# A change to a kernel

A Trainium2 kernel in Tile for eight cores. Each change is traced through the code before it is run; then its result is given, and at the end why.

## The inputs

From the reference program:

~~~python
D_MODEL = 1024
BATCH = 1
SEQ = 512
DEPTH = 1
CHUNK = 64
GMLP_BLOCK = 128
GMLP_WIDTH = D_MODEL
GMLP_GROUPS = 8
GMLP_GROUP_DIM = GMLP_WIDTH // GMLP_GROUPS
MLSTM_HEADS = 4
MLSTM_HEAD_DIM = 256
MLSTM_WIDTH = MLSTM_HEADS * MLSTM_HEAD_DIM
CONV_K = 4
FFN_DIM = 4 * D_MODEL
EPS = 1e-6
OFF_U = 0
OFF_V = OFF_U + GMLP_WIDTH
OFF_Q = OFF_V + GMLP_WIDTH
OFF_K = OFF_Q + MLSTM_WIDTH
OFF_MV = OFF_K + MLSTM_WIDTH
OFF_O = OFF_MV + MLSTM_WIDTH
OFF_I = OFF_O + MLSTM_WIDTH
OFF_F = OFF_I + MLSTM_HEADS
OFF_GA = OFF_F + MLSTM_HEADS
OFF_GB = OFF_GA + D_MODEL
IN_COLS = OFF_GB + D_MODEL
kernel_name = "hybrid_gmlp_mlstm_adaln_block"
_first_inputs = setup_float32
_narrow_inputs = setup_float32
~~~

The reference program's inputs, by name, type and shape, before any split over the cores:

~~~text
x: bfloat16 [1, 512, 1024]
c: bfloat16 [1, 1024]
w_ada: bfloat16 [1, 1024, 6144]
b_ada: bfloat16 [1, 6144]
norm1_g: bfloat16 [1, 1024]
w_in: bfloat16 [1, 1024, 8200]
conv_w: bfloat16 [1, 4, 2048]
conv_b: bfloat16 [1, 2048]
mlstm_gate_b: bfloat16 [1, 2, 4]
gmlp_ln_g: bfloat16 [1, 1024]
gmlp_ln_b: bfloat16 [1, 1024]
gmlp_ws: bfloat16 [1, 8, 128, 128]
gmlp_bs: bfloat16 [1, 8, 128]
mlstm_hn_g: bfloat16 [1, 1024]
w_out: bfloat16 [1, 1024, 1024]
norm2_g: bfloat16 [1, 1024]
w_ff1: bfloat16 [1, 1024, 4096]
w_ff2: bfloat16 [1, 4096, 1024]
final_g: bfloat16 [1024]
~~~

## The kernel

This version passes the check below.

~~~python
import math
import numpy as np
import concourse.bass as bass
from concourse import mybir
from concourse.libnrt import (
    TRN2_NUM_CORES_PER_NODE,
    PhysicalAddress,
    get_dma_mask_from_physical,
    logical_to_physical_core_id,
)
AF = mybir.ActivationFunctionType
OP = mybir.AluOpType
AX = mybir.AxisListType
BF = mybir.dt.bfloat16
F32 = mybir.dt.float32
G8 = [list(range(8))]
EPS = 1e-6
NODE = TRN2_NUM_CORES_PER_NODE
def input_shard_spec():
    ax = ("core_a", "core_b", "hbm")
    return {
        "x": (None, ax, None),
        "c": (None, ax),
        "w_ada": (None, ax, None),
        "gmlp_ln_g": (None, ax),
        "gmlp_ln_b": (None, ax),
        "mlstm_hn_g": (None, ax),
        "norm2_g": (None, ax),
        "final_g": (ax,),
        "gmlp_ws": (None, ax, None, None),
        "gmlp_bs": (None, ax, None),
        "w_out": (None, None, ax),
        "w_ff1": (None, None, ax),
        "w_ff2": (None, None, ax),
    }
def kernel(tc, ins, outs):
    nc = tc.nc
    ET = mybir.EngineType
    with (
        tc.sbuf_pool(name="sb", bufs=1) as sb,
        tc.psum_pool(name="ps", bufs=6) as psp,
        tc.psum_pool(name="psl", bufs=1) as psl,
        tc.manual_schedule(engines={ET.PE, ET.Activation, ET.DVE, ET.Pool, ET.SP}),
    ):
        emit(tc, nc, sb, psp, psl, ins, outs[0])
def emit(tc, nc, sb, psp, psl, ins, out):
    V_, S_, P_, G_ = nc.vector, nc.scalar, nc.tensor, nc.gpsimd
    def tile(shape, dt, name):
        return sb.tile(shape, dt, name=name)
    def psf():
        return psp.tile([128, 512], F32, name="pf", tag="ps")
    def psb():
        return psp.tile([128, 1024], BF, name="pb", tag="ps")
    post, lanes, link = [], [], {}
    def spread(*pairs):
        sem = lanes.pop(0)
        inc = 0
        for d, s in pairs:
            inc += post[0].remote_dma_broadcast_einops(d, s, remote_sem=sem, repeat="R p f -> S p R f")
        return sem, inc, [d for d, _ in pairs]
    def scatter(dst, src):
        sem = lanes.pop(0)
        inc = post[0].remote_dma_broadcast_einops(dst, src, remote_sem=sem, rearrange="R p S f -> S p R f")
        return sem, inc, [dst]
    def pair_send(dst, src):
        sem = lanes.pop(0)
        for arm in tc.SwitchCoreId([mybir.EngineType.Pool], n=4 * NODE):
            r = arm.logical % 8
            peer = arm.logical - r + (r ^ 1)
            phys = logical_to_physical_core_id(peer % NODE, arm.node_id_4, trn_type="TRN2")
            pa = PhysicalAddress.from_phys(phys)
            mask = get_dma_mask_from_physical(arm.pa.phys, phys)
            post[0].remote_dma(dst, src, remote_sem=sem, pid=pa.pnc, routing_id=pa.rid, dma_engine_mask=mask)
            n = bin(mask).count("1")
        return sem, n, [dst]
    def arrive(*key):
        sem, inc, outs_ = link.pop(key)
        post[0].wait_inc(sem, inc, acquire=outs_)
    def after(inst, prev):
        tc.add_manual_dep(inst.ins, prev.ins.name, mybir.DependencyInfo(mybir.DependencyClass.Sync, mybir.DependencyReason.DATA), reason="pace loads")
    tab = np.zeros((8, 20), np.float32)
    for r in range(8):
        tab[r, r] = 1.0
        tab[r, 8 + r // 2] = 1.0
        tab[r, 12 + (r // 2) * 2] = 0.5
        tab[r, 12 + (r // 2) * 2 + 1] = 0.5
    dtab = nc.inline_tensor(tab, name="seltab")
    crow = tile([1, 128], BF, "crow")
    pk1 = tile([48, 128], BF, "pk1")
    pkn = tile([8, 128], BF, "pkn")
    pk3 = tile([4, 128], BF, "pk3")
    gb8 = tile([128, 8], BF, "gb8")
    wsn = tile([128, 128], BF, "wsn")
    brow = tile([1, 128], BF, "brow")
    bsrow = tile([1, 128], BF, "bsrow")
    xt = tile([64, 1024], BF, "xt")
    dma, adma, gdma = nc.sync.dma_start, nc.scalar.dma_start, nc.gpsimd.dma_start
    nhalf = tile([128, 4], F32, "nhalf")
    V_.memset(nhalf[:], -0.5)
    dummy = tile([128, 4], F32, "dummy")
    def preload(func):
        S_.activation(dummy[:], nhalf[:], func, scale=-1.0)
    mod1 = tile([128, 8, 16], F32, "mod1")
    xg = [tile([128, 8, 256], BF, f"xg{h}") for h in range(2)]
    xoT = tile([128, 8, 64], BF, "xoT")
    other = [tile([128, 2, 256], BF, f"other{c}") for c in range(2)]
    sta = [tile([128, 8, 8], F32, f"sta{c}") for c in range(2)]
    mod2 = tile([128, 8, 32], F32, "mod2")
    mgall = [tile([128, 8, 256], BF, f"ma{c}") for c in range(2)]
    hall = [tile([128, 8, 256], BF, f"hall{c}") for c in range(2)]
    hsall = [tile([128, 8, 2], F32, f"hsall{c}") for c in range(2)]
    gfa = [[tile([128, 8, 256], BF, f"gfa{c}{f}") for f in range(4)] for c in range(2)]
    oa = {b: tile([128, 8, 128], BF, f"oa{b}") for b in (2, 3)}
    osa = {b: tile([128, 8, 1], F32, f"osa{b}") for b in (2, 3)}
    oa01 = tile([128, 8, 256], BF, "oa01")
    osa01 = tile([128, 8, 2], F32, "osa01")
    landing = [mod1, xoT, mod2, oa01, osa01] + xg + other + sta + mgall + hall + hsall + gfa[0] + gfa[1] + [d[b] for d in (oa, osa) for b in (2, 3)]
    whole = tc.collective(replica_groups=G8, shared_outs=[x[:] for x in landing], sems=23)
    cc = whole.__enter__()
    lanes.extend(cc.sems)
    post.append(cc)
    xos = tile([128, 8, 64], BF, "xos")
    preload(AF.Tanh)
    dma(out=xt[:], in_=ins["x"][0])
    wada1 = tile([128, 2048], BF, "wada1")
    dma(out=wada1[:], in_=ins["w_ada"][0][:, 0:2048])
    pid = nc.sync.partition_id()
    adma(out=crow[:], in_=ins["c"][:, :])
    adma(out=pk1[:], in_=ins["b_ada"][0].rearrange("(k p) -> k p", p=128))
    win_v = ins["w_in"][0].rearrange("(k p) n -> p k n", p=128)
    sel = tile([128, 20], F32, "sel")
    pkc = tile([10, 128], BF, "pkc")
    wg8 = tile([128, 8, 8], BF, "wg8")
    wcol = {}
    def colw(nm, off):
        w = tile([128, 8, 128], BF, f"w_{nm}")
        wcol[nm] = w
        return w[:], win_v[:, :, bass.ds(pid * 128 + off, 128)]
    wqo, wqi = colw("q", 2048)
    dma(out=wqo, in_=wqi)
    wko, wki = colw("k", 3072)
    adma(out=wg8[:], in_=win_v[:, :, 6144:6152])
    dma(out=sel[:], in_=dtab[bass.ds(pid, 1), :].to_broadcast([128, 20]))
    dma(out=pkc[0:8, :], in_=ins["conv_w"][0].rearrange("j (a n) -> j a n", a=2)[:, :, bass.ds(pid * 128, 128)])
    dma(out=pkc[8:10, :], in_=ins["conv_b"][0].rearrange("(a n) -> a n", a=2)[:, bass.ds(pid * 128, 128)])
    dma(out=wko[:, 0:4, :], in_=wki[:, 0:4, :])
    identf = tile([128, 128], F32, "identf")
    G_.memset(identf[:], 1.0)
    G_.affine_select(out=identf[:], in_=identf[:], compare_op=OP.is_equal, fill=0.0, base=0, pattern=[[-1, 128]], channel_multiplier=1)
    gdma(out=pkn[:], in_=ins["norm1_g"][0].rearrange("(k p) -> k p", p=128))
    gdma(out=gb8[:], in_=ins["mlstm_gate_b"][:, :, :].rearrange("a b c -> a (b c)").to_broadcast([128, 8]))
    triu = tile([128, 128], F32, "triu")
    G_.memset(triu[:], 1.0)
    G_.affine_select(out=triu[:], in_=triu[:], compare_op=OP.is_ge, fill=0.0, base=0, pattern=[[1, 128]], channel_multiplier=-1)
    maskb = tile([128, 128], F32, "maskb")
    G_.memset(maskb[:], 0.0)
    G_.affine_select(out=maskb[:], in_=maskb[:], compare_op=OP.is_ge, fill=1e30, base=0, pattern=[[1, 128]], channel_multiplier=-1)
    zerob = tile([128, 512], BF, "zerob")
    V_.memset(zerob[:], 0.0)
    ident = tile([128, 128], BF, "ident")
    V_.tensor_copy(ident[:], identf[:])
    zeros = tile([128, 512], F32, "zeros")
    V_.memset(zeros[:], 0.0)
    onesf = tile([128, 128], F32, "onesf")
    V_.memset(onesf[:], 1.0)
    onesb = tile([128, 1], BF, "onesb")
    V_.memset(onesb[:], 1.0)
    epsc = tile([128, 1], F32, "epsc")
    V_.memset(epsc[:], EPS)
    halfc = tile([128, 1], F32, "halfc")
    V_.memset(halfc[:], 0.5)
    onesr = tile([1, 128], BF, "onesr")
    V_.memset(onesr[:], 1.0)
    ln64 = tile([128, 1], F32, "ln64")
    V_.memset(ln64[:], math.log(64.0))
    halo = tile([128, 2, 515], BF, "halo")
    V_.memset(halo[:, :, 0:3], 0.0)
    epsD = [tile([128, 4], F32, f"epsD{c}") for c in range(2)]
    for c in range(2):
        V_.memset(epsD[c][:], EPS)
    spx = tile([128, 4], F32, "spx")
    V_.memset(spx[:, 0:1], 0.0)
    selw = tile([128, 8, 8], F32, "selw")
    V_.memset(selw[:, 0:4, :], 0.125)
    pw = psl.tile([128, 512], F32, name="pw")
    pnum = psl.tile([128, 512], F32, name="pnum")
    used = [192]
    def misc(n):
        a = used[0]
        used[0] += n
        return pw[:, a:a + n]
    def warm(n, w=192):
        for _ in range(n):
            P_.matmul(pnum[:, 0:w], zerob[:, 0:128], zerob[:, 0:w], start=True, stop=True)
    pp = misc(67)
    P_.matmul(pp[:, 0:1], crow[:, :], ident[0:1, 0:1], start=True, stop=True)
    cf = tile([128, 1], F32, "cf")
    ct = tile([128, 1], F32, "ct")
    cact = tile([128, 1], BF, "cact")
    ssq = tile([64, 2], F32, "ssq")
    rst = tile([64, 1], F32, "rst")
    junk = tile([64, 512], BF, "junk")
    junk2 = tile([64, 512], BF, "junk2")
    xs = tile([64, 1024], BF, "xs")
    xst = [tile([128, 256], BF, f"xst{h}") for h in range(2)]
    pxT = psb()
    v1 = tile([128, 56], F32, "v1")
    vC = tile([128, 10], F32, "vC")
    cbh = tile([128, 2], F32, "cbh")
    m1s = tile([128, 16], F32, "m1s")
    m1 = tile([128, 16], F32, "m1")
    A1 = tile([128, 8], F32, "A1")
    xn = [tile([128, 512], BF, f"xn{k}") for k in range(8)]
    order = [0, 1, 3, 2, 4, 5, 7, 6]
    def xn_h(h):
        for k in order[4 * h:4 * h + 4]:
            src = xg[h][:, :, (k % 4) * 64:(k % 4) * 64 + 64]
            dst = xn[k][:].rearrange("p (r t) -> p r t", t=64)
            if k in (3, 7):
                S_.activation(dst, src, AF.Identity, bias=m1[:, k:k + 1], scale=A1[:, k:k + 1])
            else:
                V_.tensor_scalar(dst, src, A1[:, k:k + 1], m1[:, k:k + 1], op0=OP.mult, op1=OP.add)
    def proj(nm, p_, js=range(8)):
        s = slice(0, 512)
        for j in js:
            k = order[j]
            P_.matmul(p_[:, s], wcol[nm][:, k, :], xn[k][:, s], start=(j == 0), stop=(j == 7))
    sqh = tile([128, 4], F32, "sqh")
    def halves(b, i):
        dsq(junk2[:, 0:512], xt[b][:, 0:512], sqh[:, i:i + 1])
        S_.activation(junk[:, 0:512], xt[b][:, 512:1024], AF.Square, accum_out=sqh[:, i + 1:i + 2])
    def halves_add(b, i):
        V_.tensor_tensor(ssq[:, b:b + 1], sqh[:, i:i + 1], sqh[:, i + 1:i + 2], op=OP.add)
    V_.scalar_tensor_tensor(junk2[:], in0=xt[:, 0:512], scalar=1.0, in1=xt[:, 0:512], op0=OP.mult, op1=OP.mult, accum_out=ssq[:, 0:1])
    S_.activation(ct[:], pp[:, 0:1], AF.Tanh, scale=0.5)
    S_.activation(junk[:], xt[:, 512:1024], AF.Square, accum_out=ssq[:, 1:2])
    V_.tensor_scalar(cf[:], pp[:, 0:1], 0.5, None, op0=OP.mult)
    V_.tensor_scalar(rst[:], ssq[:, 0:1], ssq[:, 1:2], 1024 * EPS, op0=OP.add, op1=OP.add)
    G_.tensor_tensor(rst[:], rst[:], nhalf[0:64, 0:1], op=OP.pow)
    V_.scalar_tensor_tensor(cact[:], in0=ct[:], scalar=1.0, in1=cf[:], op0=OP.add, op1=OP.mult)
    V_.tensor_scalar(xs[:], xt[:], rst[:, 0:1], 32.0, op0=OP.mult, op1=OP.mult)
    preload(AF.Softplus)
    pm = misc(16)
    warm(9)
    for j in range(16):
        P_.matmul(pm[:, j:j + 1], wada1[:, j * 128:(j + 1) * 128], cact[:, 0:1], start=True, stop=True)
    P_.matmul(pp[:, 1:49], pk1[:, :], ident[0:48, 0:48], start=True, stop=True)
    V_.tensor_copy(v1[:, 0:48], pp[:, 1:49])
    for k in range(8):
        P_.transpose(pxT[:, k * 64:(k + 1) * 64], xs[:, k * 128:(k + 1) * 128], ident[0:64, 0:64])
    i_m1s = V_.scalar_tensor_tensor(m1s[:], in0=v1[:, 0:16], scalar=0.125, in1=pm, op0=OP.mult, op1=OP.add)
    link["m", 1] = spread((mod1[:], m1s[:]))
    for h in range(2):
        i_xst = V_.tensor_copy(xst[h][:], pxT[:, h * 256:(h + 1) * 256])
        link["x", h] = spread((xg[h][:], xst[h][:]))
    after(dma(out=wko[:, 4:8, :], in_=wki[:, 4:8, :]), i_xst)
    P_.matmul(pp[:, 49:57], pkn[:, :], ident[0:8, 0:8], start=True, stop=True)
    V_.tensor_copy(v1[:, 48:56], pp[:, 49:57])
    warm(4)
    P_.matmul(pp[:, 57:67], pkc[:, :], ident[0:10, 0:10], start=True, stop=True)
    V_.tensor_copy(vC[:], pp[:, 57:67])
    V_.tensor_scalar(cbh[:], vC[:, 8:10], 0.5, None, op0=OP.mult)
    pxo = psb()
    for k in range(8):
        P_.transpose(pxo[:, k * 64:(k + 1) * 64], xt[:, k * 128:(k + 1) * 128], ident[0:64, 0:64])
    S_.copy(xos[:].rearrange("p s t -> p (s t)"), pxo[:, 0:512])
    link["x", 2] = scatter(xoT[:], xos[:])
    warm(12)
    arrive("m", 1)
    arrive("x", 0)
    arrive("x", 1)
    arrive("x", 2)
    pq = psf()
    pk_ = psf()
    dg = tile([128, 8, 128], BF, "dg")
    V_.tensor_reduce(m1[:], mod1[:].rearrange("p r j -> p j r"), axis=AX.X, op=OP.add)
    V_.scalar_tensor_tensor(A1[:], in0=m1[:, 8:16], scalar=1.0, in1=v1[:, 48:56], op0=OP.add, op1=OP.mult)
    for a in range(2):
        for j in range(4):
            (V_, G_)[a].tensor_scalar(dg[:, a * 4 + j, :], ident[:], vC[:, j * 2 + a:j * 2 + a + 1], None, op0=OP.mult)
    wn = tile([128, 8, 256], BF, "wn")
    dma(out=wsn[:], in_=ins["gmlp_ws"][0, 0])
    dma(out=wn[:, :, 128:256], in_=win_v[:, :, bass.ds(pid * 128 + 4096, 128)])
    dma(out=wn[:, :, 0:128], in_=win_v[:, :, bass.ds(pid * 128 + 1024, 128)])
    gdma(out=brow[:], in_=ins["gmlp_ln_b"][:, :])
    gdma(out=bsrow[:], in_=ins["gmlp_bs"][0])
    for nm, off in (("ga", 6152), ("u", 0)):
        o_, i_ = colw(nm, off)
        dma(out=o_, in_=i_)
    adma(out=pk3[0:1, :], in_=ins["gmlp_ln_g"][:, :])
    adma(out=pk3[1:2, :], in_=ins["mlstm_hn_g"][:, :])
    adma(out=pk3[2:3, :], in_=ins["norm2_g"][:, :])
    adma(out=pk3[3:4, :], in_=ins["final_g"][:].unsqueeze(0))
    wada2 = tile([128, 4096], BF, "wada2")
    wgb, wo = colw("gb", 7176), colw("o", 5120)
    a2 = [(wada2[:, 2048 * q:2048 * q + 2048], ins["w_ada"][0][:, 2048 + 2048 * q:4096 + 2048 * q]) for q in range(2)]
    dma(out=a2[0][0], in_=a2[0][1])
    xn_h(0)
    wgt = tile([128, 16, 4], F32, "wgt")
    wg2 = tile([128, 16], BF, "wg2")
    V_.tensor_tensor(wgt[:], wg8[:].rearrange("p k (g h) -> p (k g) h", h=4), sel[:, 8:12].unsqueeze(1).to_broadcast([128, 16, 4]), op=OP.mult)
    with nc.allow_low_precision("one-hot selection, exact in bf16"):
        V_.tensor_reduce(wg2[:], wgt[:], axis=AX.X, op=OP.add)
    gbt = tile([128, 2, 4], F32, "gbt")
    gb2 = tile([128, 2], F32, "gb2")
    V_.tensor_tensor(gbt[:], gb8[:].rearrange("p (g h) -> p g h", h=4), sel[:, 8:12].unsqueeze(1).to_broadcast([128, 2, 4]), op=OP.mult)
    V_.tensor_reduce(gb2[:], gbt[:], axis=AX.X, op=OP.add)
    xn_h(1)
    V_.tensor_copy(selw[:, 4:8, :], sel[:, 12:20].unsqueeze(1).to_broadcast([128, 4, 8]))
    mine = [tile([128, 2, 256], BF, f"mine{c}") for c in range(2)]
    def conv(c):
        p_ = psf()
        t0 = c * 256
        for i in range(2):
            for j in range(4):
                P_.matmul(p_[:, i * 256:(i + 1) * 256], dg[:, i * 4 + j, :], halo[:, i, t0 + j:t0 + j + 256], start=(j == 0), stop=(j == 3))
        return p_
    ths = [[tile([128, 256], F32, f"th{c}{i}") for i in range(2)] for c in range(2)]
    def silu_act(c, p_):
        for i in range(2):
            S_.activation(ths[c][i][:], p_[:, i * 256:(i + 1) * 256], AF.Tanh, scale=0.5, bias=cbh[:, i:i + 1])
    def silu_dve(c, p_):
        for i in range(2):
            V_.tensor_scalar(ths[c][i][:], ths[c][i][:], 1.0, None, op0=OP.add)
        for i in range(2):
            last = V_.scalar_tensor_tensor(mine[c][:, i, :], in0=p_[:, i * 256:(i + 1) * 256], scalar=vC[:, 8 + i:9 + i], in1=ths[c][i][:], op0=OP.add, op1=OP.mult)
        link["e", c] = pair_send(other[c][:], mine[c][:])
        arrive("e", c)
        return last
    def load_after(inst, *pairs):
        for i, (o, src) in enumerate(pairs):
            d = dma(out=o, in_=src)
            if i == 0:
                after(d, inst)
    wout = tile([128, 8, 128], BF, "wout")
    wff1 = tile([128, 8, 512], BF, "wff1")
    wff1p = wff1[:].rearrange("p k (q f) -> p k f q", f=4)
    wc = tile([128, 8, 4, 128], BF, "wc")
    def wc_part(a, n):
        return wc[:, a:a + n, :, :].rearrange("q r f n -> q r (f n)"), ins["w_ff2"][0, a * 512:(a + n) * 512, :].rearrange("(r q f) n -> q r (f n)", q=128, f=4)
    pnat = [None, None]
    def nat(c, b):
        if b == 0:
            pnat[c] = psf()
        t0 = (2 * c + b) * 128
        for k in range(8):
            P_.matmul(pnat[c][:, b * 256:(b + 1) * 256], xn[k][:, t0:t0 + 128], wn[:, k, :], start=(k == 0), stop=(k == 7))
    Mb = tile([128, 512], BF, "Mb")
    dM = tile([128, 4, 128], F32, "dM")
    E = [tile([128, 512 - 128 * b], BF, f"E{b}") for b in range(4)]
    def dmask(c):
        V_.tensor_tensor(dM[:, 2 * c:2 * c + 2, :], Mb[:, c * 256:(c + 1) * 256].rearrange("p (b t) -> p b t", t=128), maskb[:].unsqueeze(1).to_broadcast([128, 2, 128]), op=OP.add)
    def expo(b, t0, t1, masked=False):
        src = dM[:, b, :] if masked else Mb[:, t0:t1]
        S_.activation(E[b][:, t0 - b * 128:t1 - b * 128], src, AF.Exp, scale=-1.0, bias=ac[:, b:b + 1])
    V = tile([128, 4, 129], BF, "V")
    V_.memset(V[:, :, 128:129], 1.0)
    def vcopy(c):
        S_.copy(V[:, 2 * c:2 * c + 2, 0:128], pnat[c][:].rearrange("p (b n) -> p b n", n=256)[:, :, 128:256])
    Mc = tile([128, 4], F32, "Mc")
    pmc = misc(4)
    def mcol(b):
        P_.matmul(pmc[:, b:b + 1], Mb[:, b * 128:(b + 1) * 128], ident[:, 0:1], start=True, stop=True)
    sm = tile([128, 4], F32, "sm")
    P = [tile([128, 512 - 128 * b], BF, f"P{b}") for b in range(4)]
    pend = {}
    def scores(c):
        t1 = (c + 1) * 256
        todo = []
        for b in range(2 * c + 2):
            t0 = max(b * 128, c * 256)
            todo.append((b, t0, t1 - t0))
        banks = []
        outs_ = []
        off = 512
        for b, t0, n in todo:
            if off + n > 512:
                banks.append(psf())
                off = 0
            s = banks[-1][:, off:off + n]
            off += n
            tt = t0 - c * 256
            P_.matmul(s, mine[b // 2][:, 1, (b % 2) * 128:(b % 2 + 1) * 128], mine[c][:, 0, tt:tt + n], start=True, stop=False)
            P_.matmul(s, other[b // 2][:, 1, (b % 2) * 128:(b % 2 + 1) * 128], other[c][:, 0, tt:tt + n], start=False, stop=True)
            outs_.append((b, t0, n, s))
        pend[c] = outs_
    def pmul_one(c, i):
        b, t0, n, s = pend[c][i]
        e0 = t0 - b * 128
        return V_.tensor_tensor(P[b][:, e0:e0 + n], s, E[b][:, e0:e0 + n], op=OP.mult)
    def pmul(c):
        for i in range(len(pend[c])):
            last = pmul_one(c, i)
        return last
    pn = [pnum[:, tb * 129:(tb + 1) * 129] for tb in range(3)] + [misc(129)]
    den = tile([128, 4], F32, "den")
    gvn = tile([128, 4, 128], BF, "gvn")
    st = [tile([128, 4, 2], F32, f"st{c}") for c in range(2)]
    bn = tile([128, 8, 6], F32, "bn")
    sq = tile([128, 2, 4], F32, "sqm")
    Dt = tile([128, 4], F32, "Dt")
    def nums(c):
        for b in range(2):
            tb = 2 * c + b
            for s in range(tb + 1):
                P_.matmul(pn[tb], P[s][:, (tb - s) * 128:(tb - s + 1) * 128], V[:, s, :], start=(s == 0), stop=(s == tb))
    def gelu_nat(c):
        S_.activation(gvn[:, 2 * c:2 * c + 2, :], pnat[c][:].rearrange("p (b n) -> p b n", n=256)[:, :, 0:128], AF.Gelu_apprx_tanh)
    def bnstat(c, src, kind, extra=None):
        for b in range(2):
            j = c * 4 + kind * 2 + b
            V_.bn_stats(bn[:, j, :], src(2 * c + b))
            if extra is not None:
                next(extra)
        for b in range(2):
            j = c * 4 + kind * 2 + b
            V_.bn_aggr(st[c][:, kind * 2 + b, :], bn[:, j, :])
            if extra is not None:
                next(extra, None)
    def stat_send(c, *more):
        V_.tensor_tensor(sq[:, c, :], st[c][:, :, 0], st[c][:, :, 0], op=OP.mult)
        done = V_.tensor_tensor(st[c][:, :, 1], st[c][:, :, 1], sq[:, c, :], op=OP.add)
        link["st", c] = spread((sta[c][:], st[c][:].rearrange("p b f -> p (b f)")), *more)
        return done
    def floors(c):
        d = den[:, 2 * c:2 * c + 2]
        D = Dt[:, 2 * c:2 * c + 2]
        for b in range(2):
            V_.tensor_copy(den[:, 2 * c + b:2 * c + b + 1], pn[2 * c + b][:, 128:129])
        yield
        V_.scalar_tensor_tensor(D, in0=d, scalar=-1.0, in1=sm[:, 2 * c:2 * c + 2], op0=OP.mult, op1=OP.max)
        yield
        V_.tensor_tensor(D, d, D, op=OP.max)
        yield
        V_.scalar_tensor_tensor(epsD[c][:, 2:4], in0=D, scalar=EPS, in1=D, op0=OP.mult, op1=OP.mult)
        yield
    red = [tile([128, 4, 2], F32, f"red{c}") for c in range(2)]
    rs = [tile([128, 4], F32, f"rs{c}") for c in range(2)]
    def stat_use(c):
        tm = tile([128, 8, 8], F32, f"tm{c}")
        first = V_.tensor_tensor(tm[:], sta[c][:].rearrange("p r f -> p f r"), selw[:], op=OP.mult)
        V_.tensor_reduce(red[c][:].rearrange("p b f -> p (b f)"), tm[:], axis=AX.X, op=OP.add)
        V_.tensor_tensor(rs[c][:], red[c][:, :, 0], red[c][:, :, 0], op=OP.mult)
        V_.tensor_tensor(rs[c][:], red[c][:, :, 1], rs[c][:], op=OP.subtract)
        V_.tensor_tensor(rs[c][:], rs[c][:], epsD[c][:], op=OP.add)
        G_.tensor_tensor(rs[c][:], rs[c][:], nhalf[:], op=OP.pow)
        return first
    acts = {}
    def gate(nm, c):
        t0 = c * 256
        p_ = psf()
        for k in range(8):
            P_.matmul(p_[:, 0:256], wcol[nm][:, k, :], xn[k][:, t0:t0 + 256], start=(k == 0), stop=(k == 7))
        a = tile([128, 256], BF, f"{nm}_a{c}")
        if nm == "u":
            S_.activation(a[:], p_[:, 0:256], AF.Gelu_apprx_tanh)
        else:
            S_.activation(a[:], p_[:, 0:256], AF.Tanh, scale=0.5)
        acts[nm, c] = a
    head_src = lambda tb: pn[tb][:, 0:128]
    gelu_src = lambda tb: gvn[:, tb, :]
    U1 = [None, None]
    UZ = [None, None]
    Gt = [None, None]
    def premerge_a(c):
        u1 = tile([128, 256], BF, f"U1{c}")
        S_.activation(u1[:], acts["ga", c][:], AF.Identity, bias=halfc[:, 0:1], scale=0.5)
        V_.tensor_tensor(u1[:], u1[:], acts["u", c][:], op=OP.mult)
        U1[c] = u1
    def premerge_b(c):
        gt = tile([128, 256], BF, f"Gt{c}")
        S_.activation(gt[:], acts["gb", c][:], AF.Identity, bias=v2h[:, 0:1], scale=v2h[:, 0:1])
        Gt[c] = gt
    vn = tile([128, 4, 128], BF, "vn")
    hn = tile([128, 4, 128], BF, "hn")
    mix = {}
    fin_m = {}
    def hv(c):
        for b in range(2):
            tb = 2 * c + b
            V_.tensor_scalar(vn[:, tb, :], gvn[:, tb, :], red[c][:, b, 0:1], rs[c][:, b:b + 1], op0=OP.subtract, op1=OP.mult)
        for b in range(2):
            tb = 2 * c + b
            last = V_.tensor_scalar(hn[:, tb, :], pn[tb][:, 0:128], red[c][:, 2 + b, 0:1], rs[c][:, 2 + b:3 + b], op0=OP.subtract, op1=OP.mult)
        return last
    def mixalloc(c):
        mix[c] = psb(), psf()
    def mixtr(c):
        phT, pmix = mix[c]
        for b in range(2):
            P_.matmul(pmix[:, b * 128:(b + 1) * 128], vn[:, 2 * c + b, :], wsT[:], start=True, stop=True)
        for b in range(2):
            P_.transpose(phT[:, b * 128:(b + 1) * 128], hn[:, 2 * c + b, :], ident[:])
    def combz(c):
        phT, pmix = mix[c]
        uz = tile([128, 256], BF, f"UZ{c}")
        V_.scalar_tensor_tensor(uz[:].rearrange("p (b t) -> p b t", t=128), in0=pmix[:, 0:256].rearrange("p (b t) -> p b t", t=128), scalar=v2[:, 0:1], in1=T2[:].unsqueeze(1).to_broadcast([128, 2, 128]), op0=OP.mult, op1=OP.add)
        V_.tensor_tensor(uz[:], uz[:], U1[c][:], op=OP.mult)
        UZ[c] = uz
    def comb(c):
        phT, pmix = mix[c]
        m1 = tile([128, 256], BF, f"m1{c}")
        m = tile([128, 256], BF, f"m{c}")
        V_.tensor_tensor(m1[:], phT[:, 0:256], Gt[c][:], op=OP.mult)
        V_.scalar_tensor_tensor(m1[:], in0=acts["o", c][:], scalar=1.0, in1=m1[:], op0=OP.add, op1=OP.mult)
        done = V_.tensor_tensor(m[:], m1[:], UZ[c][:], op=OP.add)
        link["ma", c] = spread((mgall[c][:], m[:]))
        return done
    hT = tile([128, 512], BF, "hT")
    hTt = tile([128, 4, 128], BF, "hTt")
    own = tile([128, 4], F32, "own")
    A2 = tile([128, 1], F32, "A2")
    sh2 = tile([128, 8], BF, "sh2")
    b1r = tile([1, 512], BF, "b1r")
    b1p = b1r[:].rearrange("p (q f) -> p f q", f=4)
    po_, hq_, hA_ = {}, {}, {}
    def out_mm(c):
        po_[c] = psf()
        for k in range(8):
            P_.matmul(po_[c][:, 0:256], wout[:, k, :], mgall[c][:, k, :], start=(k == 0), stop=(k == 7))
    def out_h(c):
        h = hT[:, c * 256:(c + 1) * 256]
        V_.scalar_tensor_tensor(h, in0=po_[c][:, 0:256], scalar=own[:, 0:1], in1=xoT[:].rearrange("p r t -> p (r t)")[:, c * 256:(c + 1) * 256], op0=OP.mult, op1=OP.add)
        hq_[c] = tile([128, 256], BF, f"hq{c}")
        hA_[c] = tile([128, 256], BF, f"hA{c}")
        S_.activation(hq_[c][:], h, AF.Square)
        return V_.tensor_scalar(hA_[c][:], h, A2[:, 0:1], None, op0=OP.mult)
    def out_st(c):
        pst = misc(2)
        for b in range(2):
            P_.matmul(pst[:, b:b + 1], hq_[c][:, b * 128:(b + 1) * 128], onesb[:], start=True, stop=True)
        s = tile([128, 2], F32, f"hs{c}")
        V_.tensor_copy(s[:], pst)
        link["h", c] = spread((hall[c][:], hA_[c][:]), (hsall[c][:], s[:]))
    def residual(c):
        pt = psb()
        for b in range(2):
            P_.transpose(pt[:, b * 128:(b + 1) * 128], hT[:, (2 * c + b) * 128:(2 * c + b + 1) * 128], ident[:])
        S_.copy(hTt[:, 2 * c:2 * c + 2, :], pt[:, 0:256].rearrange("p (b t) -> p b t", t=128))
    def rstd_cols(src, nb, name):
        r = tile([128, nb], F32, name)
        V_.tensor_reduce(r[:], src, axis=AX.X, op=OP.add)
        S_.activation(r[:], r[:], AF.Sqrt, scale=1.0 / 1024, bias=epsc[:, 0:1])
        V_.reciprocal(r[:], r[:])
        return r
    pff = {}
    std_, r2_, srow_, ft_ = {}, {}, {}, {}
    def ff1_mm(c, f):
        pff[c, f] = psf()
        p_ = pff[c, f][:, 0:256]
        for k in range(8):
            P_.matmul(p_, wff1p[:, k, f, :], hall[c][:, k, :], start=(k == 0), stop=False)
    def ff1_r(c):
        r2 = tile([128, 2], F32, f"hr{c}")
        sd = tile([128, 2], BF, f"sd{c}")
        first = V_.tensor_reduce(r2[:], hsall[c][:].rearrange("p r b -> p b r"), axis=AX.X, op=OP.add)
        S_.activation(sd[:], r2[:], AF.Sqrt, scale=1.0 / 1024, bias=epsc[:, 0:1])
        V_.tensor_scalar(r2[:], r2[:], 1.0 / 1024, EPS, op0=OP.mult, op1=OP.add)
        V_.reciprocal(r2[:], r2[:])
        std_[c], r2_[c] = sd, r2
        return first
    def ff1_row(c):
        prow = psf()
        for b in range(2):
            P_.matmul(prow[0:1, b * 128:(b + 1) * 128], std_[c][:, b:b + 1], ident[:], start=True, stop=True)
        srow_[c] = tile([1, 256], BF, f"srow{c}")
        S_.copy(srow_[c][:], prow[0:1, 0:256])
    def ff1_aug(c, f):
        P_.matmul(pff[c, f][:, 0:256], b1p[0:1, f, :], srow_[c][0:1, :], start=False, stop=True)
    def ff1_act(c, f):
        p_ = pff[c, f][:, 0:256]
        ft_[c, f] = tile([128, 256], BF, f"ft{c}{f}")
        t1 = tile([128, 256], BF, f"t1{c}{f}")
        S_.activation(t1[:], p_, AF.Relu)
        V_.tensor_tensor(ft_[c, f][:], t1[:], t1[:], op=OP.mult)
    pf2 = {}
    def ff_send(c, f):
        link["f", c, f] = spread((gfa[c][f][:], ft_[c, f][:]))
    def ff2(c, f, blocks=(0, 1)):
        for b in blocks:
            if f == 0:
                pf2[c, b] = psf()
            for r in range(8):
                P_.matmul(pf2[c, b][:, 0:128], gfa[c][f][:, r, b * 128:(b + 1) * 128], wc[:, r, f, :], start=(f == 0 and r == 0), stop=(f == 3 and r == 7))
    gf = tile([128, 2, 128], F32, "gf")
    def fin(c, bs, name):
        nb = len(bs)
        y = tile([128, nb * 128], BF, f"y{name}")
        h2 = tile([128, nb, 128], F32, f"h2{name}")
        s = tile([128, nb], F32, f"os{name}")
        hj = tile([128, 128], F32, f"hj{name}")
        for i, b in enumerate(bs):
            V_.scalar_tensor_tensor(h2[:, i, :], in0=pf2[c, b][:, 0:128], scalar=r2_[c][:, b:b + 1], in1=gf[:, 0, :], op0=OP.mult, op1=OP.mult)
        V_.tensor_tensor(h2[:], h2[:], hTt[:, 2 * c + bs[0]:2 * c + bs[0] + nb, :], op=OP.add)
        for i in range(nb):
            S_.activation(hj[:], h2[:, i, :], AF.Square, accum_out=s[:, i:i + 1])
        V_.tensor_tensor(y[:].rearrange("p (b n) -> p b n", n=128), h2[:], gf[:, 1, :].unsqueeze(1).to_broadcast([128, nb, 128]), op=OP.mult)
        return y, s
    def scale_out(b, src, r, split):
        ot = tile([128, 8, 128], BF, f"ot{b}")
        o = ot[:].rearrange("p r n -> p (r n)")
        if split == "dve":
            V_.tensor_scalar(ot[:], src, r, None, op0=OP.mult)
            dma(out=out[0, b * 128:(b + 1) * 128, :], in_=o)
        elif split == "act":
            S_.activation(ot[:], src, AF.Copy, scale=r)
            dma(out=out[0, b * 128:(b + 1) * 128, :], in_=o)
        else:
            V_.tensor_scalar(ot[:, 0:6, :], src[:, 0:6, :], r, None, op0=OP.mult)
            S_.activation(ot[:, 6:8, :], src[:, 6:8, :], AF.Copy, scale=r)
            dma(out=out[0, b * 128:(b + 1) * 128, 0:768], in_=o[:, 0:768])
            adma(out=out[0, b * 128:(b + 1) * 128, 768:1024], in_=o[:, 768:1024])
    def rstd_out(n, osa, nb):
        return rstd_cols(osa[:].rearrange("p r b -> p b r"), nb, f"or{n}")
    proj("q", pq, range(4))
    proj("k", pk_, range(4))
    proj("q", pq, range(4, 8))
    pg = misc(8)
    for b in range(4):
        for k in range(8):
            P_.matmul(pg[:, b * 2:b * 2 + 2], xn[k][:, b * 128:(b + 1) * 128], wg2[:, 2 * k:2 * k + 2], start=(k == 0), stop=(k == 7))
    gv = tile([128, 4, 2], F32, "gv")
    V_.tensor_tensor(gv[:], pg.rearrange("p (b g) -> p b g", g=2), gb2[:].unsqueeze(1).to_broadcast([128, 4, 2]), op=OP.add)
    sp = tile([128, 4], F32, "sp")
    S_.activation(sp[:], gv[:, :, 1], AF.Softplus, scale=-1.0)
    preload(AF.Exp)
    V_.tensor_tensor_scan(spx[:, 1:4], sp[:, 0:3], zeros[:, 0:3], 0.0, OP.add, OP.add)
    V_.tensor_copy(halo[:, 0, 3:515], pq[:])
    proj("k", pk_, range(4, 6))
    pF = misc(4)
    P_.matmul(pF, triu[:], sp[:], start=True, stop=False)
    P_.matmul(pF, onesf[:], spx[:], start=False, stop=True)
    proj("k", pk_, range(6, 8))
    Fn = tile([128, 4], F32, "Fn")
    ac = tile([128, 4], F32, "ac")
    acb = tile([128, 4], BF, "acb")
    V_.tensor_copy(Fn[:], pF)
    V_.tensor_tensor(acb[:], gv[:, :, 0], Fn[:], op=OP.add)
    V_.tensor_tensor(ac[:], gv[:, :, 0], Fn[:], op=OP.add)
    pab = psf()
    for b in range(4):
        P_.matmul(pab[:, b * 128:(b + 1) * 128], acb[:, b:b + 1].to_broadcast([128, 128]), ident[:], start=True, stop=True)
    pws = psb()
    P_.transpose(pws[:, 0:128], wsn[:], ident[:])
    V_.tensor_copy(halo[:, 1, 3:515], pk_[:])
    V_.tensor_tensor_scan(Mb[:, 0:256], pab[:, 0:256], zeros[:, 0:256], 0.0, OP.max, OP.max)
    dmask(0)
    wsT = tile([128, 128], BF, "wsT")
    V_.tensor_copy(wsT[:], pws[:, 0:128])
    V_.memset(wsT[64:128, 0:64], 0.0)
    pc0 = conv(0)
    silu_act(0, pc0)
    pc1 = conv(1)
    expo(0, 0, 128, True)
    expo(0, 128, 256)
    expo(1, 128, 256, True)
    silu_act(1, pc1)
    i_ex0 = silu_dve(0, pc0)
    load_after(i_ex0, a2[1])
    V_.tensor_tensor_scan(Mb[:, 256:512], pab[:, 256:512], zeros[:, 0:256], Mb[:, 255:256], OP.max, OP.max)
    nat(0, 0)
    nat(0, 1)
    vcopy(0)
    for b in range(4):
        mcol(b)
    dmask(1)
    expo(0, 256, 512)
    expo(1, 256, 512)
    expo(2, 384, 512)
    expo(2, 256, 384, True)
    expo(3, 384, 512, True)
    V_.tensor_tensor(Mc[:], pmc, Fn[:], op=OP.subtract)
    i_ex1 = silu_dve(1, pc1)
    load_after(i_ex1, wgb)
    scores(0)
    i_p0 = pmul(0)
    S_.activation(sm[:], Mc[:], AF.Exp, scale=-1.0, bias=ln64[:, 0:1])
    preload(AF.Gelu_apprx_tanh)
    v2 = tile([128, 4], F32, "v2")
    v2h = tile([128, 1], F32, "v2h")
    m2s = tile([128, 32], F32, "m2s")
    mod2r = tile([128, 4, 8], F32, "mod2r")
    nat(1, 0)
    nums(0)
    nat(1, 1)
    pp3 = psb()
    P_.transpose(pp3[:, 16:20], pk3[:, :], ident[0:4, 0:4])
    gelu_nat(0)
    bnstat(0, head_src, 1)
    V_.tensor_copy(v2[:], pp3[:, 16:20])
    V_.tensor_scalar(v2h[:], v2[:, 1:2], 0.25, None, op0=OP.mult)
    bnstat(0, gelu_src, 0)
    i_ss0 = stat_send(0)
    load_after(i_ss0, wo, (wout[:], ins["w_out"][0].rearrange("(k p) n -> p k n", p=128)), (wff1[:, 0:4, :], ins["w_ff1"][0].rearrange("(k p) n -> p k n", p=128)[:, 0:4, :]))
    rrow = tile([1, 128], BF, "rrow")
    scores(1)
    pr = psf()
    P_.matmul(pr[0:1, 0:128], onesb[:], wsT[:], start=True, stop=True)
    S_.copy(rrow[:], pr[0:1, 0:128])
    gelu_nat(1)
    S_.copy(V[:, 2:4, 0:128], pnat[1][:].rearrange("p (b n) -> p b n", n=256)[:, :, 128:256])
    fl = floors(0)
    next(fl)
    for s in range(3):
        pmul_one(1, s)
        next(fl)
    pmul_one(1, 3)
    arrive("st", 0)
    i_tm0 = stat_use(0)
    load_after(i_tm0, (wff1[:, 4:8, :], ins["w_ff1"][0].rearrange("(k p) n -> p k n", p=128)[:, 4:8, :]))
    bnstat(1, gelu_src, 0)
    gate("ga", 0)
    pm2 = misc(32)
    for j in range(32):
        P_.matmul(pm2[:, j:j + 1], wada2[:, j * 128:(j + 1) * 128], cact[:, 0:1], start=True, stop=True)
    nums(1)
    P_.matmul(pr[:, 128:256], brow[:], rrow[:], start=True, stop=False)
    P_.matmul(pr[:, 128:256], onesr[:], bsrow[:], start=False, stop=True)
    gate("u", 0)
    fl = floors(1)
    next(fl)
    bnstat(1, head_src, 1, fl)
    i_hv0 = hv(0)
    load_after(i_hv0, wc_part(0, 4))
    V_.scalar_tensor_tensor(m2s[:], in0=v1[:, 16:48], scalar=0.125, in1=pm2, op0=OP.mult, op1=OP.add)
    i_ss1 = stat_send(1, (mod2[:], m2s[:]))
    T2 = tile([128, 128], F32, "T2")
    S_.copy(T2[:], pr[:, 128:256])
    gate("gb", 0)
    premerge_a(0)
    premerge_b(0)
    gate("o", 0)
    mixalloc(0)
    mixtr(0)
    combz(0)
    i_m0 = comb(0)
    load_after(i_m0, wc_part(4, 4))
    gate("ga", 1)
    gate("u", 1)
    gate("gb", 1)
    arrive("st", 1)
    stat_use(1)
    V_.tensor_reduce(mod2r[:].rearrange("p a b -> p (a b)"), mod2[:].rearrange("p r j -> p j r"), axis=AX.X, op=OP.add)
    mf = mod2r[:]
    tmo = tile([128, 4, 8], F32, "tmo")
    V_.tensor_tensor(tmo[:], mf, sel[:, 0:8].unsqueeze(1).to_broadcast([128, 4, 8]), op=OP.mult)
    V_.tensor_reduce(own[:], tmo[:], axis=AX.X, op=OP.add)
    V_.scalar_tensor_tensor(A2[:], in0=own[:, 2:3], scalar=1.0, in1=v2[:, 2:3], op0=OP.add, op1=OP.mult)
    V_.tensor_copy(sh2[:], mf[:, 1, :])
    premerge_a(1)
    hv(1)
    premerge_b(1)
    gate("o", 1)
    arrive("ma", 0)
    out_mm(0)
    i_hA0 = out_h(0)
    mixalloc(1)
    mixtr(1)
    pb1 = psf()
    def pb1_mm(ks):
        for k in ks:
            P_.matmul(pb1[0:1, :], sh2[:, k:k + 1], wff1[:, k, :], start=(k == 0), stop=(k == 7))
    pb1_mm(range(4))
    out_st(0)
    pb1_mm(range(4, 8))
    combz(1)
    arrive("h", 0)
    comb(1)
    preload(AF.Sqrt)
    S_.copy(b1r[:], pb1[0:1, :])
    pgf = psf()
    P_.matmul(pgf[:, 0:128], own[:, 3:4].to_broadcast([128, 128]), identf[:], start=True, stop=True)
    P_.matmul(pgf[:, 128:256], v2[:, 3:4].to_broadcast([128, 128]), identf[:], start=True, stop=True)
    S_.copy(gf[:].rearrange("p a n -> p (a n)"), pgf[:, 0:256])
    residual(0)
    i_r0 = ff1_r(0)
    ff1_mm(0, 0)
    ff1_row(0)
    ff1_mm(0, 1)
    ff1_aug(0, 0)
    ff1_aug(0, 1)
    ff1_act(0, 0)
    arrive("ma", 1)
    ff_send(0, 0)
    out_mm(1)
    out_h(1)
    ff1_act(0, 1)
    ff1_mm(0, 2)
    ff1_aug(0, 2)
    out_st(1)
    ff_send(0, 1)
    ff1_act(0, 2)
    ff_send(0, 2)
    ff1_mm(0, 3)
    ff1_aug(0, 3)
    ff1_act(0, 3)
    arrive("f", 0, 0)
    ff_send(0, 3)
    residual(1)
    ff2(0, 0)
    arrive("h", 1)
    ff1_r(1)
    ff1_mm(1, 0)
    ff1_row(1)
    ff1_mm(1, 1)
    ff1_aug(1, 0)
    ff1_aug(1, 1)
    ff1_mm(1, 2)
    ff1_aug(1, 2)
    ff1_mm(1, 3)
    ff1_aug(1, 3)
    for f in range(4):
        ff1_act(1, f)
        if f == 1:
            arrive("f", 0, 1)
        if f == 3:
            arrive("f", 0, 2)
            arrive("f", 0, 3)
        ff_send(1, f)
    for f in range(1, 4):
        ff2(0, f)
    y01, s01 = fin(0, [0, 1], "a")
    arrive("f", 1, 0)
    ff2(1, 0)
    arrive("f", 1, 1)
    ff2(1, 1)
    link["o", 0] = spread((oa01[:], y01[:]), (osa01[:], s01[:]))
    arrive("f", 1, 2)
    ff2(1, 2)
    arrive("f", 1, 3)
    ff2(1, 3)
    y2, s2 = fin(1, [0], "b")
    link["o", 2] = spread((oa[2][:], y2[:]), (osa[2][:], s2[:]))
    y3, s3 = fin(1, [1], "c")
    arrive("o", 0)
    link["o", 3] = spread((oa[3][:], y3[:]), (osa[3][:], s3[:]))
    r01 = rstd_out(0, osa01, 2)
    scale_out(0, oa01[:, :, 0:128], r01[:, 0:1], "dve")
    scale_out(1, oa01[:, :, 128:256], r01[:, 1:2], "act")
    arrive("o", 2)
    arrive("o", 3)
    whole.__exit__(None, None, None)
    r2o = rstd_out(2, osa[2], 1)
    scale_out(2, oa[2][:], r2o[:, 0:1], "dve")
    r3o = rstd_out(3, osa[3], 1)
    scale_out(3, oa[3][:], r3o[:, 0:1], "both")
~~~

## The check

Each version is built for the chip and then run in the instruction-level simulator with its race detector on. The run must end, and the outputs must be finite and agree with the reference within bounds. A version can fail by a data race, a semaphore race, a deadlock, NaN or inf, wrong values, a read of memory that it has not written, or a refusal by the build. The simulator fills memory that was never written with NaN and refuses most reads of bytes that still belong to an earlier tile. Tile gives a tile its slot at its first write; tiles of one tag take their slots in the order in which the code first writes them, while other ready work may be reordered; a deadlock over slots is found when the kernel is built. The race detector takes semaphore waits and drains, with what follows from them, as order. Queue order serves between TensorE's matmuls and transposes, except in the row-tile case below; on another engine it does not order a compute instruction's write after an earlier compute instruction's read, whatever the distance. It also counts as data races, when nothing orders them, two engines on one PSUM bank and 32-partition quadrant, reads included; two matmuls from different row tiles of one tiling mode into one bank and quadrant; and two Pool instructions in which different Q7 cores both read or both write the same 16 partitions, the cores being counted from each operand's start partition. A wait on an engine's compute instruction covers its earlier compute instructions. Most reads of SBUF or PSUM bytes last written under another tensor's name are refused, padding included.

## Change 1, to the kernel above

~~~diff
--- before.py
+++ after.py
@@ -256,20 +256,14 @@
     after(dma(out=wko[:, 4:8, :], in_=wki[:, 4:8, :]), i_xst)
     P_.matmul(pp[:, 49:57], pkn[:, :], ident[0:8, 0:8], start=True, stop=True)
     V_.tensor_copy(v1[:, 48:56], pp[:, 49:57])
-    warm(4)
+    warm(7)
     P_.matmul(pp[:, 57:67], pkc[:, :], ident[0:10, 0:10], start=True, stop=True)
     V_.tensor_copy(vC[:], pp[:, 57:67])
     V_.tensor_scalar(cbh[:], vC[:, 8:10], 0.5, None, op0=OP.mult)
-    pxo = psb()
-    for k in range(8):
-        P_.transpose(pxo[:, k * 64:(k + 1) * 64], xt[:, k * 128:(k + 1) * 128], ident[0:64, 0:64])
-    S_.copy(xos[:].rearrange("p s t -> p (s t)"), pxo[:, 0:512])
-    link["x", 2] = scatter(xoT[:], xos[:])
     warm(12)
     arrive("m", 1)
     arrive("x", 0)
     arrive("x", 1)
-    arrive("x", 2)
     pq = psf()
     pk_ = psf()
     dg = tile([128, 8, 128], BF, "dg")
@@ -582,20 +576,21 @@
                 pf2[c, b] = psf()
             for r in range(8):
                 P_.matmul(pf2[c, b][:, 0:128], gfa[c][f][:, r, b * 128:(b + 1) * 128], wc[:, r, f, :], start=(f == 0 and r == 0), stop=(f == 3 and r == 7))
-    gf = tile([128, 2, 128], F32, "gf")
-    def fin(c, bs, name):
-        nb = len(bs)
-        y = tile([128, nb * 128], BF, f"y{name}")
-        h2 = tile([128, nb, 128], F32, f"h2{name}")
-        s = tile([128, nb], F32, f"os{name}")
-        hj = tile([128, 128], F32, f"hj{name}")
-        for i, b in enumerate(bs):
-            V_.scalar_tensor_tensor(h2[:, i, :], in0=pf2[c, b][:, 0:128], scalar=r2_[c][:, b:b + 1], in1=gf[:, 0, :], op0=OP.mult, op1=OP.mult)
-        V_.tensor_tensor(h2[:], h2[:], hTt[:, 2 * c + bs[0]:2 * c + bs[0] + nb, :], op=OP.add)
-        for i in range(nb):
-            S_.activation(hj[:], h2[:, i, :], AF.Square, accum_out=s[:, i:i + 1])
-        V_.tensor_tensor(y[:].rearrange("p (b n) -> p b n", n=128), h2[:], gf[:, 1, :].unsqueeze(1).to_broadcast([128, nb, 128]), op=OP.mult)
-        return y, s
+    gf = tile([128, 2, 128], BF, "gf")
+    gcol = tile([128, 2], BF, "gcol")
+    def wc_gain(a):
+        w = wc[:, a:a + 4, :, :].rearrange("p r f n -> p (r f) n")
+        V_.tensor_tensor(w, w, gf[:, 0, :].unsqueeze(1).to_broadcast([128, 16, 128]), op=OP.mult)
+    def fin_h(c, b, h2):
+        V_.scalar_tensor_tensor(h2, in0=pf2[c, b][:, 0:128], scalar=r2_[c][:, b:b + 1], in1=hTt[:, 2 * c + b, :], op0=OP.mult, op1=OP.add)
+    def fin_s(h2, s):
+        S_.activation(hj[:], h2, AF.Square, accum_out=s)
+    def fin_y(y, h2, nb):
+        V_.tensor_tensor(y, h2, gf[:, 1, :].unsqueeze(1).to_broadcast([128, nb, 128]), op=OP.mult)
+    hj = tile([128, 128], F32, "hj")
+    h2f = tile([128, 4, 128], F32, "h2f")
+    yb = tile([128, 4, 128], BF, "yb")
+    os_ = tile([128, 4], F32, "os")
     def scale_out(b, src, r, split):
         ot = tile([128, 8, 128], BF, f"ot{b}")
         o = ot[:].rearrange("p r n -> p (r n)")
@@ -610,8 +605,14 @@
             S_.activation(ot[:, 6:8, :], src[:, 6:8, :], AF.Copy, scale=r)
             dma(out=out[0, b * 128:(b + 1) * 128, 0:768], in_=o[:, 0:768])
             adma(out=out[0, b * 128:(b + 1) * 128, 768:1024], in_=o[:, 768:1024])
-    def rstd_out(n, osa, nb):
-        return rstd_cols(osa[:].rearrange("p r b -> p b r"), nb, f"or{n}")
+    def rstd_a(src, nb, n):
+        r = tile([128, nb], F32, f"or{n}")
+        V_.tensor_reduce(r[:], src[:].rearrange("p r b -> p b r"), axis=AX.X, op=OP.add)
+        return r
+    def rstd_b(r):
+        S_.activation(r[:], r[:], AF.Sqrt, scale=1.0 / 1024, bias=epsc[:, 0:1])
+    def rstd_c(r):
+        V_.reciprocal(r[:], r[:])
     proj("q", pq, range(4))
     proj("k", pk_, range(4))
     proj("q", pq, range(4, 8))
@@ -630,6 +631,12 @@
     pF = misc(4)
     P_.matmul(pF, triu[:], sp[:], start=True, stop=False)
     P_.matmul(pF, onesf[:], spx[:], start=False, stop=True)
+    pxo = psb()
+    for k in range(8):
+        P_.transpose(pxo[:, k * 64:(k + 1) * 64], xt[:, k * 128:(k + 1) * 128], ident[0:64, 0:64])
+    S_.copy(xos[:].rearrange("p s t -> p (s t)"), pxo[:, 0:512])
+    link["x", 2] = scatter(xoT[:], xos[:])
+    arrive("x", 2)
     proj("k", pk_, range(6, 8))
     Fn = tile([128, 4], F32, "Fn")
     ac = tile([128, 4], F32, "ac")
@@ -721,7 +728,6 @@
     next(fl)
     bnstat(1, head_src, 1, fl)
     i_hv0 = hv(0)
-    load_after(i_hv0, wc_part(0, 4))
     V_.scalar_tensor_tensor(m2s[:], in0=v1[:, 16:48], scalar=0.125, in1=pm2, op0=OP.mult, op1=OP.add)
     i_ss1 = stat_send(1, (mod2[:], m2s[:]))
     T2 = tile([128, 128], F32, "T2")
@@ -734,7 +740,7 @@
     mixtr(0)
     combz(0)
     i_m0 = comb(0)
-    load_after(i_m0, wc_part(4, 4))
+    load_after(i_m0, wc_part(0, 4))
     gate("ga", 1)
     gate("u", 1)
     gate("gb", 1)
@@ -745,6 +751,8 @@
     tmo = tile([128, 4, 8], F32, "tmo")
     V_.tensor_tensor(tmo[:], mf, sel[:, 0:8].unsqueeze(1).to_broadcast([128, 4, 8]), op=OP.mult)
     V_.tensor_reduce(own[:], tmo[:], axis=AX.X, op=OP.add)
+    V_.tensor_copy(gcol[:, 0:1], own[:, 3:4])
+    V_.tensor_copy(gcol[:, 1:2], v2[:, 3:4])
     V_.scalar_tensor_tensor(A2[:], in0=own[:, 2:3], scalar=1.0, in1=v2[:, 2:3], op0=OP.add, op1=OP.mult)
     V_.tensor_copy(sh2[:], mf[:, 1, :])
     premerge_a(1)
@@ -754,6 +762,7 @@
     arrive("ma", 0)
     out_mm(0)
     i_hA0 = out_h(0)
+    load_after(i_hA0, wc_part(4, 4))
     mixalloc(1)
     mixtr(1)
     pb1 = psf()
@@ -769,11 +778,13 @@
     preload(AF.Sqrt)
     S_.copy(b1r[:], pb1[0:1, :])
     pgf = psf()
-    P_.matmul(pgf[:, 0:128], own[:, 3:4].to_broadcast([128, 128]), identf[:], start=True, stop=True)
-    P_.matmul(pgf[:, 128:256], v2[:, 3:4].to_broadcast([128, 128]), identf[:], start=True, stop=True)
+    P_.matmul(pgf[:, 0:128], gcol[:, 0:1].to_broadcast([128, 128]), ident[:], start=True, stop=True)
+    P_.matmul(pgf[:, 128:256], gcol[:, 1:2].to_broadcast([128, 128]), ident[:], start=True, stop=True)
     S_.copy(gf[:].rearrange("p a n -> p (a n)"), pgf[:, 0:256])
     residual(0)
     i_r0 = ff1_r(0)
+    wc_gain(0)
+    wc_gain(4)
     ff1_mm(0, 0)
     ff1_row(0)
     ff1_mm(0, 1)
@@ -819,28 +830,36 @@
         ff_send(1, f)
     for f in range(1, 4):
         ff2(0, f)
-    y01, s01 = fin(0, [0, 1], "a")
+    for b in range(2):
+        fin_h(0, b, h2f[:, b, :])
+        fin_s(h2f[:, b, :], os_[:, b:b + 1])
+    fin_y(yb[:, 0:2, :], h2f[:, 0:2, :], 2)
     arrive("f", 1, 0)
     ff2(1, 0)
     arrive("f", 1, 1)
     ff2(1, 1)
-    link["o", 0] = spread((oa01[:], y01[:]), (osa01[:], s01[:]))
+    link["o", 0] = spread((oa01[:], yb[:, 0:2, :].rearrange("p b n -> p (b n)")), (osa01[:], os_[:, 0:2]))
     arrive("f", 1, 2)
     ff2(1, 2)
     arrive("f", 1, 3)
     ff2(1, 3)
-    y2, s2 = fin(1, [0], "b")
-    link["o", 2] = spread((oa[2][:], y2[:]), (osa[2][:], s2[:]))
-    y3, s3 = fin(1, [1], "c")
     arrive("o", 0)
-    link["o", 3] = spread((oa[3][:], y3[:]), (osa[3][:], s3[:]))
-    r01 = rstd_out(0, osa01, 2)
-    scale_out(0, oa01[:, :, 0:128], r01[:, 0:1], "dve")
-    scale_out(1, oa01[:, :, 128:256], r01[:, 1:2], "act")
+    r01 = rstd_a(osa01, 2, 0)
+    rstd_b(r01)
+    for b in (0, 1):
+        h2 = h2f[:, 2 + b, :]
+        fin_h(1, b, h2)
+        fin_s(h2, os_[:, 2 + b:3 + b])
+        fin_y(yb[:, 2 + b:3 + b, :], h2f[:, 2 + b:3 + b, :], 1)
+        link["o", 2 + b] = spread((oa[2 + b][:], yb[:, 2 + b, :]), (osa[2 + b][:], os_[:, 2 + b:3 + b]))
     arrive("o", 2)
     arrive("o", 3)
     whole.__exit__(None, None, None)
-    r2o = rstd_out(2, osa[2], 1)
-    scale_out(2, oa[2][:], r2o[:, 0:1], "dve")
-    r3o = rstd_out(3, osa[3], 1)
-    scale_out(3, oa[3][:], r3o[:, 0:1], "both")
+    rstd_c(r01)
+    scale_out(0, oa01[:, :, 0:128], r01[:, 0:1], "dve")
+    scale_out(1, oa01[:, :, 128:256], r01[:, 1:2], "dve")
+    for b in (2, 3):
+        r = rstd_a(osa[b], 1, b)
+        rstd_b(r)
+        rstd_c(r)
+        scale_out(b, oa[b][:], r[:, 0:1], "dve" if b == 2 else "both")
~~~

### Trace

1. Hunks, in order.
 - `warm(4)` becomes `warm(7)`: PE writes to `pnum`.
 - `pxo`, its eight transposes, `S_.copy(xos…)`, `scatter` and `arrive("x", 2)` move from before `pq` to between the `pF` matmuls and `proj("k", pk_, range(6, 8))`: tag "ps", one lane, `xt`, `xos`, `xoT`.
 - `gf` becomes BF; `gcol` [128,2] BF is new; `fin` is split into `fin_h`, `fin_s`, `fin_y`; `wc_gain` scales `wc` in place; `hj`, `h2f`, `yb`, `os_` are shared tiles.
 - `rstd_out` is split into `rstd_a/b/c`.
 - `wc` loads move: part 0 to after `i_m0`, part 4 to after `i_hA0`.
 - `pgf` uses `gcol` and `ident`; `wc_gain(0)` and `wc_gain(4)` follow `ff1_r(0)`.
 - Tail: `arrive("o", 0)` precedes sends o2 and o3; the output scaling follows `whole.__exit__`.

2. `warm(7)`. Each matmul writes `pnum[:, 0:192]` with `start=True, stop=True` from `zerob`. `pnum` is first read for values after `nums`, whose groups begin with `start=(s == 0)`. Three more writes leave nothing behind. Closed.

3. Slots of tag "ps". Does the moved `pxo` starve a later tile? There are six slots. First writes now run pxT, pq, pk_, pxo, pab, pws: six. `pc0` takes pxT's slot, freed by the `xst` copies. `pc1` takes pq's, freed by `V_.tensor_copy(halo[:, 0, 3:515], pq[:])`, which precedes it and needs nothing from the convolution. `pnat[0]` takes pk_'s or pxo's, freed by the halo 1 copy and by the ACT copy, neither of which needs `pnat[0]`. `scores(0)` uses 256+128 columns, one bank, the other of these two slots. `pnat[1]` takes pws's, freed by the `wsT` copy. From there the sequence is as before. No cycle.

4. Accumulation around `pxo`. `proj("k", pk_, range(4, 6))` leaves pk_ open; then `pF` and the transposes come; then j=6,7 continue. The Trainium skill's PSUM page says a first matmul, and a 2-byte transpose, clears bits over its own bank and quadrants only. pk_, `pw` and `pxo` are three banks, and the `pF` pair is complete before the transposes. The sum survives.

5. Data of the moved block. `xt` has one DMA writer, `xos` one ACT writer, and the copy reads exactly the 512 written columns. Is `xoT` read before it arrives? Its first read is `out_h(0)`, far below; `acquire=outs_` covers it.

6. Could `arrive("x", 2)` hang Pool? Each core posts its scatter before it waits. The scatter needs `xos`, hence PE past `pF`, hence `spx` and `sp` (DVE, ACT), which come from x0, x1 and m arrivals already waited for. The Pool work they need (`triu`, half of `dg`) is earlier. Nothing needs Pool behind the wait, so all cores get through. Lanes: 1 (m) + 3 (x) + 2 (e) + 2 (st) + 2 (ma) + 2 (h) + 8 (f) + 3 (o) = 23, equal to `sems=23`; each pop still has its own semaphore, in the same order on all cores.

7. `gcol`. Writers are `V_.tensor_copy(gcol[:, 0:1], own[:, 3:4])`, after the reduction into `own`, and column 1 from `v2`, filled long before. Then `P_.matmul(pgf[:, 0:128], gcol[:, 0:1].to_broadcast([128, 128]), ident[:]…)` gives out[m,n] = gcol[n]. Both operands are bf16 in SBUF and output is fp32 PSUM, so legal. Column 1 came from bf16 `pk3`, thus is exact; column 0 rounds by about 2^-9.

8. `wc_gain`. The view `wc[:, a:a + 4].rearrange("p r f n -> p (r f) n")` is [128,16,128], contiguous; `gf[:, 0, :]` repeats 16 times. Values a=0 and a=4 cover all r=0..7 once. Is n the right axis? `ff2` uses `wc[:, r, f, :]` as the moving operand, so n is the output column, the one `gf[:, 0, :]` used to scale. Could `ff2` see unscaled weights, or the load overwrite scaled ones? Both loads are written before the gains and the first `ff2(0, 0)` after them; Tile orders DMA, DVE write and PE read by these accesses. In-place input and output are the same addresses, with no partial overlap, and both inputs start at partition 0.

9. Load cycles. SP waits on `i_m0`, then on `i_hA0`; both are DVE instructions before `wc_gain`, and neither reads `wc`. `gf` needs PE `pgf` and an ACT copy, written before the gains; neither waits on them. DVE only stalls, then goes on. Finite.

10. `fin_h(c, b, h2)`: PSUM `pf2` as the one PSUM tensor, `r2_` scalar, bf16 `hTt` in SBUF, fp32 out. Value: pf2·r2 + residual, with the gain inside pf2, equal to the old formula apart from bf16 rounding of weights. `fin_y` mixes fp32 and bf16 SBUF inputs, legal since the engine converts to fp32 internally. `hj` is rewritten only by ACT and never read.

11. Shared `yb`, `os_`. Does block 2's write hit bytes that the o0 send still reads? o0 reads `yb[:, 0:2, :]` and `os_[:, 0:2]`; later writes are to indices 2 and 3, disjoint bytes. Shapes: 256 into `oa01` rows, 128 into `oa[2]`, 2 and 1 columns for the sums. All match.

12. Tail. o0 is posted by every core before any waits for it, and o2, o3 are posted before their waits. `rstd_a(osa01…)` follows `arrive("o", 0)`; `rstd_b` and `rstd_c` follow in order on tile `or0`, with `r01[:, 0:1]` read after `rstd_c`. `oa01` is read after the exit, but its acquire came earlier and no later send targets it. Names `or0`, `or2`, `or3` are distinct.

13. Space. h2f 2048 and yb 1024 bytes replace equal totals; hj falls from 1536 to 512, gf from 1024 to 512; gcol adds little. No growth.

14. Weighing. No ordering, slot or hang fault was found. The riskiest new access is the in-place scaling of `wc`, closed by `wc_gain(4)` standing after both loads and before `ff2(0, 0)`. What remains is precision, two bf16 roundings on the gated FFN term, about the size of those already present. A pass is expected.

Verdict before the run: it passes the check (chance of passing: 88 in 100).

### Result

The version passed the check.

## Why change 1 passed

A near version read memory that it had not written, or went out of bounds:

~~~text
concourse.bass_interp.WorkerFailure: Worker process crashed during simulation: 1 (exit code 1), 2 (exit code 1), 3 (exit code 1), 4 (exit code 1), 5 (exit code 1), 6 (exit code 1), 7 (exit code 1), 8 (exit code 1)
Worker 1 raised RuntimeError: Attempt to read data for sbuf tensor yb_411 (id: 150) accessed memory that's uninitialized
(The other workers' errors are in this exception's `raised`, and on stderr.)
~~~

From that version to this one:

~~~diff
--- before.py
+++ after.py
@@ -845,17 +845,15 @@
     ff2(1, 3)
     arrive("o", 0)
-    for b in (2, 3):
-        link["o", b] = spread((oa[b][:], yb[:, b, :]), (osa[b][:], os_[:, b:b + 1]))
+    r01 = rstd_a(osa01, 2, 0)
+    rstd_b(r01)
+    for b in (0, 1):
+        h2 = h2f[:, 2 + b, :]
+        fin_h(1, b, h2)
+        fin_s(h2, os_[:, 2 + b:3 + b])
+        fin_y(yb[:, 2 + b:3 + b, :], h2f[:, 2 + b:3 + b, :], 1)
+        link["o", 2 + b] = spread((oa[2 + b][:], yb[:, 2 + b, :]), (osa[2 + b][:], os_[:, 2 + b:3 + b]))
     arrive("o", 2)
     arrive("o", 3)
     whole.__exit__(None, None, None)
-    r01 = rstd_a(osa01, 2, 0)
-    fin_h(1, 0, h2f[:, 2, :])
-    rstd_b(r01)
-    fin_s(h2f[:, 2, :], os_[:, 2:3])
-    fin_y(yb[:, 2:3, :], h2f[:, 2:3, :], 1)
-    fin_h(1, 1, h2f[:, 3, :])
-    fin_s(h2f[:, 3, :], os_[:, 3:4])
-    fin_y(yb[:, 3:4, :], h2f[:, 3:4, :], 1)
     rstd_c(r01)
     scale_out(0, oa01[:, :, 0:128], r01[:, 0:1], "dve")
~~~

The easiest place to break is the tail, where `fin` was taken apart and block results became columns of the shared tiles `yb` and `os_`. A send is a read of its source, so both columns must be written earlier in the code than `spread`.

Here each trip of `for b in (0, 1)` runs `fin_h(1, b, h2)`, `fin_s(h2, os_[:, 2 + b:3 + b])` and `fin_y(yb[:, 2 + b:3 + b, :], ...)`, and only then `link["o", 2 + b] = spread((oa[2 + b][:], yb[:, 2 + b, :]), ...)`. Tile records the send as a reader of those writes and makes it wait.

The near version sent `yb[:, b, :]` for b in (2, 3) right after `arrive("o", 0)` and called `fin_y` for indices 2 and 3 only after `whole.__exit__`. At the send, only `yb[:, 0:2, :]` had been written. The message fits: tensor `yb_411` "accessed memory that's uninitialized". The text is printed for worker 1; all eight workers crashed. It names no instruction, but the code reads `yb` only in its three sends, and the send of indices 0 and 1 follows their `fin_y`, so the reader is the send of index 2 or 3. The deciding rule, that a read gets only writers earlier in the code, comes from the code order and this message.

The in-place gain holds too: `wc_gain(0)` and `wc_gain(4)` stand after both `wc` loads and before `ff2(0, 0)`.

On a chip. No chip run of this version is shown, and a pass in the simulator leaves that open.

The trace in hindsight. The forecast was right. Step 6 is false in its picture of `arrive`: `wait_inc` as called here only declares the count and holds no engine, so there is no Pool wait to hang at or get through; later accesses of `xoT`, first in `out_h(0)`, wait. It also lists half of `dg` as needed there, though `dg` is first read by `conv`, after the scatter. Step 11 came nearest to the deciding place: it showed that o0 reads indices 0 and 1 while later writes go to 2 and 3, and that shapes match. It never stated that `fin_y` and `fin_s` for index 2 + b precede their `spread`, which is exactly what the near version lacked, and step 14 ranked the `wc` scaling as riskiest instead. Step 6's lane count recounts to 23. The pass settles step 14's doubt about two extra bf16 roundings, and the build, which would have found a deadlock over slots, bears out step 3's "No cycle".

To carry over. When separate result tiles are merged into columns of one tile and sends are moved, check for every column that its writers stand before the send that reads it.
